# A change to a kernel

A Trainium2 kernel in Tile for eight cores. Each change is traced through the code before it is run; then its result is given, and at the end why.

## The inputs

From the reference program:

~~~python
D_MODEL = 1024
BATCH = 1
SEQ = 1024
DEPTH = 1
CTX_LEN = 256
GRID_W = 64
D_RNN = 1024
N_LRU_BLOCKS = 16
LRU_BLOCK = D_RNN // N_LRU_BLOCKS
CONV_W = 4
LRU_C = 8.0
N_HEADS = 16
HEAD_DIM = 64
D_NA = N_HEADS * HEAD_DIM
WIN_R = 8
WIN_C = 16
QBLK_C = 16
KBLK_C = 32
ROPE_BASE = 10000.0
N_EXPERTS = 16
D_EXPERT = 2048
EC_CAPACITY = 2
IN_SIZES = (D_RNN, D_RNN, D_NA, D_NA, D_NA, D_MODEL, D_MODEL)
N_IN = sum(IN_SIZES)
EPS = 1e-6
NEG_INF = -1e30
kernel_name = 'hybrid_rglru_natten_ecmoe_dit_layer'
_drawn_inputs = setup_float32
def setup_float32(seed: int = 0) -> dict:
    key = jax.random.key(0)
    ks = jax.random.split(key, 24)
    f32 = jnp.float32
    def nrm(k, shape, fan_in):
        return jax.random.normal(k, shape, f32) * (fan_in ** -0.5)
    def small(k, shape):
        return 0.02 * jax.random.normal(k, shape, f32)
    u = jax.random.uniform(ks[14], (DEPTH, 2, D_RNN), f32, minval=0.9, maxval=0.999)
    p = u ** (1.0 / LRU_C)
    lam = jnp.log(p) - jnp.log1p(-p)
    return {
        'x': jax.random.normal(ks[0], (BATCH, SEQ, D_MODEL), f32),
        'c': jax.random.normal(ks[1], (BATCH, D_MODEL), f32),
        'ctx': jax.random.normal(ks[2], (BATCH, CTX_LEN, D_MODEL), f32),
        'c_ctx': jax.random.normal(ks[3], (D_MODEL,), f32),
        'w_mod': nrm(ks[4], (DEPTH, D_MODEL, 6 * D_MODEL), D_MODEL),
        'b_mod': small(ks[5], (DEPTH, 6 * D_MODEL)),
        'w_in': nrm(ks[6], (DEPTH, D_MODEL, N_IN), D_MODEL),
        'b_in': small(ks[7], (DEPTH, N_IN)),
        'conv_w': nrm(ks[8], (DEPTH, CONV_W, D_RNN), CONV_W),
        'conv_b': small(ks[9], (DEPTH, D_RNN)),
        'lru_wa': nrm(ks[10], (DEPTH, 2, N_LRU_BLOCKS, LRU_BLOCK, LRU_BLOCK), LRU_BLOCK),
        'lru_ba': small(ks[11], (DEPTH, 2, D_RNN)),
        'lru_wi': nrm(ks[12], (DEPTH, 2, N_LRU_BLOCKS, LRU_BLOCK, LRU_BLOCK), LRU_BLOCK),
        'lru_bi': small(ks[13], (DEPTH, 2, D_RNN)),
        'lru_lambda': lam,
        'na_rpb': 0.1 * jax.random.normal(ks[15], (DEPTH, N_HEADS, 2 * WIN_R - 1, 2 * WIN_C - 1), f32),
        'w_proj_rnn': nrm(ks[16], (DEPTH, D_RNN, D_MODEL), D_RNN),
        'w_proj_na': nrm(ks[17], (DEPTH, D_NA, D_MODEL), D_NA),
        'w_out': nrm(ks[18], (DEPTH, D_MODEL, D_MODEL), D_MODEL),
        'w_router': nrm(ks[19], (DEPTH, D_MODEL, N_EXPERTS), D_MODEL),
        'w_exp_gate': nrm(ks[20], (DEPTH, N_EXPERTS, D_MODEL, D_EXPERT), D_MODEL),
        'w_exp_up': nrm(ks[21], (DEPTH, N_EXPERTS, D_MODEL, D_EXPERT), D_MODEL),
        'w_exp_down': nrm(ks[22], (DEPTH, N_EXPERTS, D_EXPERT, D_MODEL), D_EXPERT),
        'final_norm': 1.0 + small(ks[23], (D_MODEL,)),
    }
def setup_float32(seed=0):
    import zlib
    import numpy as np
    out = dict(_drawn_inputs(seed))
    spreads = {}
    factors = {'lru_ba': 22.211, 'lru_bi': 8.0, 'na_rpb': 23.407, 'final_norm': 8.725}
    for name, (base, spread) in spreads.items():
        noise = np.random.default_rng([zlib.crc32(name.encode()), seed]).standard_normal(out[name].shape)
        drawn = base * np.exp(spread * noise) if base else spread * noise
        out[name] = __import__('jax').numpy.asarray(drawn.astype(out[name].dtype))
    for name, factor in factors.items():
        out[name] = (out[name] * factor).astype(out[name].dtype)
    return out
def setup_inputs():
    return {k: jnp.asarray(v).astype(jnp.bfloat16) for k, v in setup_float32(0).items()}
~~~

## The kernel

This version passes the check below. Parts that the changes do not touch are left out, as marked.

~~~python
from contextlib import ExitStack
import ml_dtypes
import numpy as np
import concourse.bass as bass
from concourse import mybir
from concourse.libnrt import PhysicalAddress, get_dma_mask_from_physical, logical_to_physical_core_id
from concourse.kernels.custom_comms.mesh import (
    tile_mesh_allgather_device,
    tile_mesh_alltoall_device,
    tile_mesh_reducescatter_device,
)
F32 = mybir.dt.float32
BF16 = mybir.dt.bfloat16
AF = mybir.ActivationFunctionType
ALU = mybir.AluOpType
AX = mybir.AxisListType
GROUPS = [list(range(8))]
KS = (0, 8, 24, 32)
TY = (0, 1, 1, 2)
ALL3 = ("core_a", "core_b", "hbm")
def input_shard_spec():
    return {
# ... lines 23 to 36 left out
    ident = np.eye(128, dtype=np.float32)
# ... lines 38 to 75 left out
def kernel(tc, ins, outs):
    nc = tc.nc
    V, S, G, T, SP = nc.vector, nc.scalar, nc.gpsimd, nc.tensor, nc.sync
    pid = nc.partition_id()
# ... lines 80 to 85 left out
    rpb_d = nc.dram_tensor("rpb_pad", [1, 1088], BF16)
    tw_d = nc.dram_tensor("tw_scr", [16, 3 * 38 * 32], BF16)
    xg_d = nc.dram_tensor("xg_scr", [1024, 1024], BF16)
    def mms(out_ap, pairs):
        n = len(pairs)
        for i, (l, r) in enumerate(pairs):
            T.matmul(out_ap, lhsT=l, rhs=r, start=(i == 0), stop=(i == n - 1))
# ... lines 93 to 97 left out
    ):
        def psS(name="psS"):
            return PS.tile([128, 2, 512], F32, name=name, tag="S", bufs=2)
        def psM(shape, dt=F32, name="psM"):
            return PS.tile(shape, dt, name=name, tag="mm", bufs=3)
        def ps1(shape, dt=F32, name="ps1"):
            return PS.tile(shape, dt, name=name, tag="sm", bufs=1)
        def flat(ap):
            return ap.rearrange("p a b -> p (a b)")
        cnt = [0]
        def at(kb, shape, dt=BF16, name="t", bufs=None):
            cnt[0] += 1
            kw = {} if bufs is None else {"bufs": bufs, "tag": name}
            nm = f"{name}_{cnt[0]}" if bufs is None else name
            return M.tile(shape, dt, name=nm, offset=int(kb * 1024), **kw)
        SLOTS = [8 * i for i in range(8)] + [98 + 8 * i for i in range(5)] + [64 + 8 * i for i in range(4)]
        def warm(n):
            pw_ = ps1([128, 384], name="warm")
            for _ in range(n):
                T.matmul(pw_[:], lhsT=ident, rhs=cst[:], start=True, stop=True)
        def slot(i):
            return at(SLOTS[i], [128, 8, 512], name="w")
        cst = K.tile([128, 384], BF16, name="cst")
        ident = cst[:, 0:128]
        rotm = cst[:, 128:256]
        tri = cst[:, 256:384]
        prm = K.tile([128, 24], F32, name="prm")
        prm2 = K.tile([128, 6], F32, name="prm2")
        mod1 = K.tile([128, 8, 4], F32, name="mod1")
        mod2 = K.tile([128, 8, 4], F32, name="mod2")
        yrT = K.tile([128, 8, 128], BF16, name="yrT")
        ynT = K.tile([128, 8, 128], BF16, name="ynT")
        sgT = K.tile([128, 8, 256], BF16, name="sgT")
        wrt = K.tile([128, 8, 16], BF16, name="wrt")
        ones = K.tile([128, 128], BF16, name="ones")
        V.memset(ones[:], 1.0)
        if True:
            prmb = K.tile([128, 24], BF16, name="prmb")
            prmm = K.tile([128, 6], BF16, name="prmm")
            ccb = K.tile([128, 8, 2], BF16, name="ccb")
            win = at(84, [128, 8, 7, 128], name="win")
            JC = {0: (0, 0), 2: (0, 1), 4: (0, 2), 6: (0, 3), 7: (0, 4), 1: (1, 0), 3: (1, 1), 5: (1, 2)}
            xTg = at(64, [128, 8, 8, 128], name="xTg")
            xTo = at(124, [128, 8, 128], name="xTo")
            cTt = [at(80 + 2.5 * q_, [128, 5 - 2 * q_, 256], name="cT") for q_ in range(2)]
            def xT(j, c0, n):
                return xTg[:, c0 // 128:(c0 + n) // 128, j, :]
            def cT(j, c0, n):
                return cTt[JC[j][0]][:, JC[j][1], c0:c0 + n]
            xraw = [at(98 + 2 * i, [128, 1024], name="xraw") for i in range(10)]
# ... lines 148 to 166 left out
            epst = K.tile([128, 1], F32, name="epst")
            V.memset(epst[:], 1e-6)
            def xload(i):
                src = ins["x"][0, i * 128:(i + 1) * 128, :] if i < 8 else ins["ctx"][0, (i - 8) * 128:(i - 7) * 128, :]
                SP.dma_start(out=xraw[i][:], in_=src)
# ... lines 172 to 178 left out
            def wload(s):
                SP.dma_start(out=win[:, :, s, :], in_=winv[:, :, s, bass.ds(pid * 128, 128)])
# ... lines 181 to 191 left out
            cth = K.tile([128, 16], F32, name="cth")
            ccf = ccb[:].rearrange("p j v -> p (j v)")
            S.activation(out=cth[:], in_=ccf, func=AF.Tanh, scale=0.5)
            sqd = K.tile([128, 1], F32, name="sqd")
            S.activation(out=sqd[:], in_=epst[:], func=AF.Sqrt)
            V.scalar_tensor_tensor(out=cth[:], in0=cth[:], scalar=1.0, in1=ccf, op0=ALU.add, op1=ALU.mult)
            cs = K.tile([128, 8, 2], BF16, name="cs")
# ... lines 199 to 201 left out
            ss = K.tile([128, 10], F32, name="ss")
            rs = K.tile([128, 10], F32, name="rs")
            sd = K.tile([128, 10], F32, name="sd")
            def stat(src, i, eng):
                junk = at(118 + 2 * (i % 2), [128, 1024], name=f"junk{i % 2}", bufs=1)
                if eng is S:
                    S.activation(out=junk[:], in_=src[:], func=AF.Square, accum_out=ss[:, i:i + 1])
                else:
                    V.tensor_tensor_reduce(
                        out=junk[:], in0=src[:], in1=src[:], scale=1.0, scalar=0.0,
                        op0=ALU.mult, op1=ALU.add, accum_out=ss[:, i:i + 1],
                    )
            pm = ps1([128, 4], name="pm")
            mine1 = K.tile([128, 4], F32, name="mine1")
# ... lines 216 to 231 left out
            JJ = {0: 0, 2: 0, 4: 0, 6: 0, 7: 0, 1: 1, 3: 1, 5: 1}
            def mod_ev(dst, src, j, v):
                if JJ[j] == 0:
                    V.tensor_scalar(out=dst, in0=src, scalar1=mod1[:, j, 2 + v:3 + v], scalar2=mod1[:, j, v:v + 1], op0=ALU.mult, op1=ALU.add)
                else:
                    S.activation(out=dst, in_=src, func=AF.Identity, scale=mod1[:, j, 2 + v:3 + v], bias=mod1[:, j, v:v + 1])
# ... lines 238 to 268 left out
            def wtloads(tok):
                for nm in ("w_proj_rnn", "w_proj_na", "w_out"):
                    for hh in range(2):
                        wt[nm, hh] = slot(len(wt))
                        G.tensor_copy(out=wt[nm, hh][0:1, 0, 0:1], in_=tok)
                        SP.dma_start(out=wt[nm, hh][:], in_=ins[nm][0].rearrange("(j p) n -> p j n", p=128)[:, :, 512 * hh:512 * hh + 512])
                SP.dma_start(out=wrt[:], in_=ins["w_router"][0].rearrange("(j p) e -> p j e", p=128))
                loadc(0, 2)
            echunks = {}
            def eload(key, t_):
                e, part, a, b = key
                if part == "d":
                    src = ins["w_exp_down"][0, e].rearrange("(k p) d -> p k d", p=128)[:, 8 * b:8 * b + 8, 512 * a:512 * a + 512]
                else:
                    nm = "w_exp_gate" if part == "g" else "w_exp_up"
                    src = ins[nm][0, e].rearrange("(j p) f -> p j f", p=128)[:, :, 512 * a:512 * a + 512]
                SP.dma_start(out=t_[:], in_=src)
                echunks[key] = t_
# ... lines 287 to 292 left out
            CSLOT = [6, 7] + list(range(8, 17)) + list(range(0, 6)) + [6, 7] + list(range(8, 13))
            def loadc(lo, hi, tok=None):
                for n in range(lo, hi):
                    t_ = slot(CSLOT[n])
                    if tok is not None:
                        G.tensor_copy(out=t_[0:1, 0, 0:1], in_=tok)
                    eload(order[n], t_)
# ... lines 300 to 313 left out
            warm(8)
            def zmm(ps_ap, s, src, c0, n):
                o = ps_ap.rearrange("p (a b) -> p a b", b=128) if src is xT else ps_ap
                mms(o, [(win[:, j, s, :], src(j, c0, n)) for j in range(8)])
            hb = K.tile([128, 4], F32, name="hb")
            sp4 = K.tile([128, 2], F32, name="sp4")
            nsp4 = K.tile([128, 2], F32, name="nsp4")
            bq = K.tile([128, 1], F32, name="bq")
# ... lines 322 to 341 left out
            hbg = K.tile([128, 2], F32, name="hbg")
            V.tensor_scalar(out=hbg[:], in0=prm[:, 5:7], scalar1=0.5, scalar2=None, op0=ALU.mult)
            yrnn = at(193, [128, 8, 128], name="yrnn")
            gts = {}
            def zev(s, src, c0, n, dst, scale=None, bias_=None, act=False):
                p = psM([128, n], name="pz")
                zmm(p[:], s, src, c0, n)
                if s == 1 or act:
                    kw = {} if scale is None else {"scale": scale}
                    S.activation(out=dst, in_=p[:], func=AF.Identity, bias=prm[:, s:s + 1] if bias_ is None else bias_, **kw)
                elif scale is None:
                    V.tensor_scalar(out=dst, in0=p[:], scalar1=prm[:, s:s + 1], scalar2=None, op0=ALU.add)
                else:
                    V.tensor_scalar(out=dst, in0=p[:], scalar1=prm[:, s:s + 1], scalar2=scale, op0=ALU.add, op1=ALU.mult)
            def qk_a(which, c):
                nat = at(167, [128, 512], name="nat", bufs=2)
                if which == 0:
                    zev(2, xT, 512 * c, 512, nat[:], 0.125, bq[:], act=True)
                else:
                    zev(3, xT, 512 * c, 512, nat[:])
                return nat
# ... lines 363 to 379 left out
            def conv(src, s0, d0, n):
                p = psM([128, n], name="pconv")
                mms(p[:], [(dg[:, k, :], src[:, s0 + k:s0 + k + n]) for k in range(4)])
                V.tensor_scalar(out=xc[:, d0:d0 + n], in0=p[:], scalar1=prm[:, 11:12], scalar2=None, op0=ALU.add)
            def lgate(gi, d):
                g_ = at((110, 105)[gi], [128, 1280], F32 if gi == 0 else BF16, name=f"gt{gi}", bufs=2)
                p = psS("pgate")
                p2 = psM([128, 256], name="pgate2")
                for c in range(2):
                    T.matmul(p[:, c, :], lhsT=lw[:, gi * 2 + d, :], rhs=xc[:, 256 * d + 512 * c:256 * d + 512 * c + 512], start=True, stop=True)
                T.matmul(p2[:], lhsT=lw[:, gi * 2 + d, :], rhs=xc[:, 256 * d + 1024:256 * d + 1280], start=True, stop=True)
                S.activation(out=g_[:, 0:1024], in_=flat(p[:]), func=AF.Tanh, scale=0.5, bias=hb[:, gi * 2 + d:gi * 2 + d + 1])
                S.activation(out=g_[:, 1024:1280], in_=p2[:], func=AF.Tanh, scale=0.5, bias=hb[:, gi * 2 + d:gi * 2 + d + 1])
                gts[d, gi] = g_
            def coef(d):
                a_ = at(120, [128, 1280], F32, name="a_", bufs=2)
                th = at(130, [128, 1280], name="th", bufs=2)
                S.activation(out=a_[:], in_=gts[d, 0][:], func=AF.Exp, scale=nsp4[:, d:d + 1], bias=nsp4[:, d:d + 1])
                S.activation(out=th[:], in_=gts[d, 0][:], func=AF.Tanh, scale=sp4[:, d:d + 1], bias=sp4[:, d:d + 1])
                G.tensor_tensor(out=gts[d, 0][:], in0=a_[:], in1=a_[:], op=ALU.mult)
                gts[d, 2], gts[d, 3] = a_, th
            def igate(d):
                V.scalar_tensor_tensor(out=gts[d, 1][:], in0=gts[d, 1][:], scalar=1.0, in1=xc[:, 256 * d:256 * d + 1280], op0=ALU.add, op1=ALU.mult)
# ... lines 403 to 412 left out
            def maskadd(half, tys=(0, 1, 2)):
                for ty in tys:
                    (G if half == 0 else V).tensor_tensor(
                        out=bias[:, half, ty * 2:ty * 2 + 2, :], in0=bias[:, half, ty * 2:ty * 2 + 2, :],
                        in1=maskt[:, half, ty:ty + 1, :].broadcast_to([128, 2, 384]), op=ALU.add,
                    )
# ... lines 419 to 421 left out
            mine2 = K.tile([128, 4], F32, name="mine2")
            pm2 = ps1([128, 4], name="pm2")
            for q_, s in enumerate((2, 3, 4, 5)):
                mms(pm2[:, q_:q_ + 1], [(wmB[:, j, s - 2, :], cs[:, j, 0:1]) for j in range(8)])
            V.tensor_tensor(out=mine2[:], in0=pm2[:], in1=prm2[:, 2:6], op=ALU.add)
            V.tensor_scalar(out=mine2[:, 2:3], in0=mine2[:, 2:3], scalar1=1.0, scalar2=None, op0=ALU.add)
            tile_mesh_allgather_device(tc, mod2[:], mine2[:], "R p f -> S p R f", replica_groups=GROUPS)
            wtloads(mine2[0:1, 0:1])
            qk_b(1, 0, natk0)
# ... lines 431 to 445 left out
            V.scalar_tensor_tensor(out=gts[1, 3][:], in0=gts[1, 0][:], scalar=1.0, in1=gts[1, 3][:], op0=ALU.add, op1=ALU.mult)
            S.activation(out=gts[0, 3][:], in_=gts[0, 3][:], func=AF.Sqrt, scale=0.25, bias=0.0)
            zev(4, xT, 0, 512, vT[:, 0:512], act=True)
            zev(4, xT, 512, 512, vT[:, 512:1024], act=True)
            qk_b(0, 1, natq1)
            S.activation(out=gts[1, 3][:], in_=gts[1, 3][:], func=AF.Sqrt, scale=0.25, bias=0.0)
            zev(4, cT, 0, 256, vcT[:])
            V.tensor_tensor(out=gts[0, 3][:], in0=gts[0, 3][:], in1=gts[0, 1][:], op=ALU.mult)
# ... lines 454 to 463 left out
            for c in range(2):
                zmm(p[:, c, :], 0, xT, 512 * c, 512)
            S.activation(out=ygl[:], in_=flat(p[:]), func=AF.Gelu_apprx_tanh, bias=prm[:, 0:1])
            def scan(d, lo=0, hi=1280):
                a_, th, o = gts[d, 2], gts[d, 3], gts[d, 0]
                if d == 0:
                    sl_, ini = slice(lo, hi), o[:, lo - 1:lo]
                else:
                    sl_ = slice(1279 - lo, None if hi == 1280 else 1279 - hi, -1)
                    ini = o[:, 1280 - lo:1281 - lo] if lo else None
                V.tensor_tensor_scan(out=o[:, sl_], data0=a_[:, sl_], data1=th[:, sl_], initial=ini if lo else 0.0, op0=ALU.mult, op1=ALU.add)
            scan(0)
            V.tensor_tensor(out=gts[1, 3][:], in0=gts[1, 3][:], in1=gts[1, 1][:], op=ALU.mult)
            vb = at(153, [128, 4, 4, 128], name="vb")
            vcb = at(157, [128, 2, 128], name="vcb")
            pt = psM([128, 2, 128], BF16, name="ptc")
            for b in range(2):
                T.transpose(pt[:, b, :], vcT[:, 128 * b:128 * b + 128], ident)
            S.copy(out=vcb[:], in_=pt[:])
            for rb in range(4):
                pt = psM([128, 4, 128], BF16, name="ptv")
                for j in range(4):
                    T.transpose(pt[:, j, :], vw[:, j, 128 * rb:128 * rb + 128], ident)
                if rb % 2 == 0:
                    S.copy(out=vb[:, rb], in_=pt[:])
                else:
                    V.tensor_copy(out=vb[:, rb], in_=pt[:])
            gq = []
# ... lines 492 to 495 left out
            def gate_step(n):
                for _ in range(n):
                    if not gq:
                        return
                    gi, c, j = gq.pop(0)
                    if j == 0:
# ... lines 502 to 504 left out
                    if j == 7:
                        tg = at(166, [128, 512], name="tg", bufs=1)
                        S.activation(out=tg[:], in_=p[:], func=AF.Tanh, scale=0.5, bias=hbg[:, gi:gi + 1])
                        G.tensor_scalar(
                            out=sg[:, 4 * c:4 * c + 4, 128 * gi:128 * gi + 128], in0=tg[:].rearrange("p (a b) -> p a b", b=128),
                            scalar1=0.5, scalar2=0.5, op0=ALU.mult, op1=ALU.add,
                        )
            def yrnn_out():
                hs = gts[0, 2]
                G.tensor_tensor(out=hs[:, 0:1024], in0=gts[0, 0][:, 256:1280], in1=gts[1, 0][:, 0:1024], op=ALU.add)
                G.tensor_tensor(out=flat(yrnn[:]), in0=hs[:, 0:1024], in1=ygl[:], op=ALU.mult)
                tile_mesh_alltoall_device(tc, yrT[:], yrnn[:], replica_groups=GROUPS)
            st = {}
            def stA(it):
# ... lines 519 to 525 left out
                T.matmul(sc[:, 1, 0:64], lhsT=qv, rhs=kv[:, 10:12, :], start=True, stop=False)
                T.matmul(sc[:, 0, 0:320], lhsT=ident, rhs=bt[:, 0:320], start=False, stop=True)
                T.matmul(sc[:, 1, 0:64], lhsT=ident, rhs=bt[:, 320:384], start=False, stop=True)
                nm = K.tile([128, 1], F32, name="nm", tag="nm", bufs=4)
                V.tensor_reduce(out=nm[:], in_=sc[:, :, 0:320], axis=AX.XY, op=ALU.max, negate=True)
                st[it] = [sc, nm, None]
            def stE(it):
                sc, nm, _ = st[it]
                P = at(158, [128, 640], name="P", bufs=3)
                sm = K.tile([128, 1], F32, name="sm", tag="sm", bufs=4)
                S.activation(out=P[:].rearrange("p (a b) -> p a b", a=2), in_=sc[:, :, 0:320], func=AF.Exp, bias=nm[:], accum_out=sm[:])
                st[it] = [P, sm, None]
            def stB(it):
                P, sm, _ = st[it]
                pt = psM([128, 640], BF16, name="ptp")
                for b in range(5):
                    T.transpose(pt[:, 128 * b:128 * b + 128], P[:, 128 * b:128 * b + 128], ident)
                PT = at(161.75, [128, 640], name="PT", bufs=3)
                if it % 4 == 0 or (it >= 7 and it % 2 == 0):
                    V.tensor_copy(out=PT[:], in_=pt[:])
                else:
                    S.copy(out=PT[:], in_=pt[:])
                st[it][2] = PT
            def stC(it):
                half, j, h = it // 8, (it // 2) % 4, it % 2
                _, sm, PT = st[it]
                ri = K.tile([128, 1], F32, name="ri", tag="ri", bufs=4)
# ... lines 553 to 555 left out
                osb = st["osb", it // 2]
                po = psM([128, 64], name="po")
                pr = []
                for b in range(5):
                    vv = vb[:, half + b, j, 64 * h:64 * h + 64] if b < 3 else vcb[:, b - 3, 64 * h:64 * h + 64]
                    pr.append((PT[:, 128 * b:128 * b + 128], vv))
                mms(po[:], pr)
                V.tensor_scalar(out=osb[:, 64 * h:64 * h + 64], in0=po[:], scalar1=ri[:], scalar2=None, op0=ALU.mult)
            def stD(it):
                half, j = it // 8, (it // 2) % 4
                if True:
                    pt = psM([128, 128], BF16, name="pto")
                    T.transpose(pt[:], st["osb", it // 2][:], ident)
                    V.tensor_copy(out=ynr[:, 8 * half:8 * half + 8, 16 * j:16 * j + 16], in_=pt[:].rearrange("p (r c) -> p r c", c=16)[:, ::-1, ::-1])
            g1b = at(167, [128, 1024], name="g1b")
            g2b = at(169, [128, 1024], name="g2b")
            mod2b = K.tile([128, 8, 4], BF16, name="mod2b")
            wrs = K.tile([128, 8, 16], BF16, name="wrs")
            brt = K.tile([128, 16], F32, name="brt")
            def gbc(dst, s, hh):
                pb = psM([128, 512], name="pb")
                for r in range(4):
                    T.matmul(pb[:, 128 * r:128 * r + 128], lhsT=mod2b[:, 4 * hh + r, s:s + 1].broadcast_to([128, 128]), rhs=ident, start=True, stop=True)
                S.copy(out=dst[:, 512 * hh:512 * hh + 512], in_=pb[:])
            def router_prep():
                V.tensor_copy(out=mod2b[:], in_=mod2[:])
                for j in range(8):
                    V.tensor_scalar(out=wrs[:, j, :], in0=wrt[:, j, :], scalar1=mod2[:, j, 2:3], scalar2=None, op0=ALU.mult)
                pbr = psM([128, 16], name="pbr")
                mms(pbr[:], [(mod2b[:, j, 1:2].broadcast_to([128, 128]), wrt[:, j, :]) for j in range(8)])
                V.tensor_copy(out=brt[:], in_=pbr[:])
            pas = []
            def proj_rnn(mh):
                if mh == 0:
                    pas.append(psS("pa"))
                for m in range(4):
                    mms(pas[0][:, mh, 128 * m:128 * m + 128], [(wt["w_proj_rnn", mh][:, k, 128 * m:128 * m + 128], yrT[:, k, :]) for k in range(8)])
            def proj_rnn_out():
                pa = pas.pop()
                for mh in range(2):
                    ta = at(171 + 2 * mh, [128, 512], F32, name="ta")
                    V.tensor_tensor(out=ta[:].rearrange("p (a b) -> p a b", b=128), in0=pa[:, mh].rearrange("p (a b) -> p a b", b=128), in1=sgT[:, 4 * mh:4 * mh + 4, 0:128], op=ALU.mult)
                    pas.append(ta)
            extra = {
                1: lambda: scan(1, 0, 320), 2: lambda: scan(1, 320, 640), 3: lambda: scan(1, 640, 960), 4: lambda: scan(1, 960, 1280),
                6: lambda: (yrnn_out(), loadc(2, 6, yrnn[0:1, 0, 0:1])),
                16: lambda: tile_mesh_alltoall_device(tc, sgT[:], sg[:], replica_groups=GROUPS),
            }
            gsteps = [2] * 16
            for it in range(24):
# ... lines 606 to 617 left out
                if it in extra:
                    extra[it]()
            tile_mesh_alltoall_device(tc, ynT[:], yna[:], replica_groups=GROUPS)
            proj_rnn(0)
            proj_rnn(1)
            router_prep()
            proj_rnn_out()
        if True:
            xown = at(138, [128, 1024], BF16, name="xown")
            fnb = at(140, [128, 1024], BF16, name="fnb")
            identf = at(142, [128, 1153], F32, name="identf")
            iota_t = identf[:, 128:1152]
            iota_p = identf[:, 1152:1153]
            G.tensor_copy(out=xown[0:1, 0:1], in_=yna[0:1, 0, 0:1])
            SP.dma_start(out=xown[:], in_=ins["x"][0, bass.ds(pid * 128, 128), :])
            SP.dma_start(out=identf[:], in_=identf_d[:])
            loadc(6, 11, yna[0:1, 0, 0:1])
            mixT = at(147, [128, 8, 128], name="mixT")
            for mh in range(2):
                pn = psM([128, 512], name="pn")
                for m in range(4):
                    mms(pn[:, 128 * m:128 * m + 128], [(wt["w_proj_na", mh][:, k, 128 * m:128 * m + 128], ynT[:, k, :]) for k in range(8)])
                tn = at(175, [128, 512], F32, name="f5", bufs=2)
                V.tensor_tensor(out=tn[:].rearrange("p (a b) -> p a b", b=128), in0=pn[:].rearrange("p (a b) -> p a b", b=128), in1=sgT[:, 4 * mh:4 * mh + 4, 128:256], op=ALU.mult)
                V.tensor_tensor(out=flat(mixT[:, 4 * mh:4 * mh + 4, :]), in0=pas[mh][:], in1=tn[:], op=ALU.add)
            gbc(g1b, 0, 0)
            gbc(g1b, 0, 1)
            x1 = at(155, [128, 1024], F32, name="x1")
            sq = K.tile([128, 4], F32, name="sq")
            pw = K.tile([128, 1], F32, name="pw")
            V.memset(pw[:], -0.5)
            def half_sq(src, hh, col):
                junk = at(195, [128, 512], name="junk2")
                S.activation(out=junk[:], in_=src[:, 512 * hh:512 * hh + 512], func=AF.Square, accum_out=sq[:, col + hh:col + hh + 1])
            def rms_scale(col, nm):
                V.tensor_tensor(out=sq[:, col:col + 1], in0=sq[:, col:col + 1], in1=sq[:, col + 1:col + 2], op=ALU.add)
                V.tensor_scalar(out=sq[:, col:col + 1], in0=sq[:, col:col + 1], scalar1=1.0 / 1024, scalar2=1e-6, op0=ALU.mult, op1=ALU.add)
                r_ = K.tile([128, 1], F32, name=nm + "rs")
                G.tensor_tensor(out=r_[:], in0=sq[:, col:col + 1], in1=pw[:], op=ALU.pow)
                return r_
            xb = at(173, [128, 1024], name="xb")
            xhT = at(149, [128, 8, 128], name="xhT")
            xh = at(171, [128, 1024], name="xh2")
            for hh in range(2):
                hs_ = slice(512 * hh, 512 * hh + 512)
                po = psM([128, 512], name="pout")
                mms(po[:], [(mixT[:, k, :], wt["w_out", hh][:, k, :]) for k in range(8)])
                V.tensor_tensor(out=x1[:, hs_], in0=po[:], in1=g1b[:, hs_], op=ALU.mult)
                V.tensor_tensor(out=xb[:, hs_], in0=x1[:, hs_], in1=xown[:, hs_], op=ALU.add)
                half_sq(xb, hh, 0)
            for hh in range(2):
                pt = psM([128, 4, 128], BF16, name="ptx")
                for j in range(4):
                    T.transpose(pt[:, j, :], xb[:, 512 * hh + 128 * j:512 * hh + 128 * j + 128], ident)
                S.copy(out=xhT[:, 4 * hh:4 * hh + 4, :], in_=pt[:])
            r2 = rms_scale(0, "n2")
            pl = ps1([128, 16], name="pl")
            mms(pl[:], [(xhT[:, j, :], wrs[:, j, :]) for j in range(8)])
            lg = K.tile([128, 16], F32, name="lg")
            V.scalar_tensor_tensor(out=lg[:], in0=pl[:], scalar=r2[:], in1=brt[:], op0=ALU.mult, op1=ALU.add)
            lm = K.tile([128, 1], F32, name="lm")
            V.tensor_reduce(out=lm[:], in_=lg[:], axis=AX.X, op=ALU.max, negate=True)
            ex = K.tile([128, 16], F32, name="ex")
            es = K.tile([128, 1], F32, name="es")
            S.activation(out=ex[:], in_=lg[:], func=AF.Exp, bias=lm[:], accum_out=es[:])
            gbc(g2b, 3, 0)
            gbc(g2b, 3, 1)
            warm(14)
            er = K.tile([128, 1], F32, name="er")
            V.reciprocal(out=er[:], in_=es[:])
            aff = K.tile([128, 8, 2], F32, name="aff")
            V.tensor_scalar(out=flat(aff[:]), in0=ex[:], scalar1=er[:], scalar2=None, op0=ALU.mult)
            af = K.tile([128, 8, 2], F32, name="af")
            V.tensor_scalar(out=xh[:], in0=xb[:], scalar1=r2[:], scalar2=None, op0=ALU.mult)
            tile_mesh_alltoall_device(tc, af[:], aff[:], replica_groups=GROUPS)
            tile_mesh_allgather_device(tc, xg_d[:].rearrange("(r p) f -> r p f", p=128), xh[:], "R p f -> S R p f", replica_groups=GROUPS)
            V.tensor_tensor(out=x1[:], in0=x1[:], in1=xown[:], op=ALU.add)
            loadc(11, 13, af[0:1, 0, 0:1])
            xeT = [[at(159 + 2 * e + hf, [128, 4, 128], name=f"xeT{e}{hf}") for hf in range(2)] for e in range(2)]
            GT = at(163, [128, 2, 1024], name="GT")
            idxf = K.tile([128, 2], F32, name="idxf")
            idxu = [K.tile([128, 1], mybir.dt.uint32, name=f"idxu{e}") for e in range(2)]
            ye = at(171, [128, 2, 1024], name="ye")
            mo = [at(64 + 4 * dq, [128, 8, 256], name="mo") for dq in range(4)]
            mred = [at(194 + 0.5 * dq, [128, 256], name="mred") for dq in range(4)]
            abt, rkt = {}, {}
            cq = {}
            def bcast(e):
                ab = at((181, 151)[e], [128, 1024], F32, name="abc")
                for hh in range(2):
                    pb = psM([128, 512], name="pabc")
                    for r in range(4):
                        T.matmul(pb[:, 128 * r:128 * r + 128], lhsT=af[:, 4 * hh + r, e:e + 1].broadcast_to([128, 128]), rhs=identf[:, 0:128], start=True, stop=True)
                    S.copy(out=ab[:, 512 * hh:512 * hh + 512], in_=pb[:])
                abt[e] = ab
            def diag_eq(e, Qa, lo=0):
                for i in range(lo, 8):
                    G.tensor_scalar(out=Qa[:, i, :], in0=abt[e][:, 128 * i:128 * i + 128], scalar1=af[:, i, e:e + 1], scalar2=None, op0=ALU.is_equal)
                G.tensor_tensor(out=Qa[:, lo:, :], in0=Qa[:, lo:, :], in1=tri3.broadcast_to([128, 8 - lo, 128]), op=ALU.mult)
            tri3 = cst[:, 256:384].rearrange("p (o c) -> p o c", o=1)
            def rank_first():
                ab = abt[0]
                C = {}
                for i in (7, 6):
                    C[i] = at((189, 191)[i - 6], [128, 1024], name=f"C{i}")
                    s_ = slice(0, 128 * (i + 1))
                    S.activation(out=C[i][:, s_], in_=ab[:, s_], func=AF.Sign, scale=-1.0, bias=af[:, i, 0:1])
                    S.activation(out=C[i][:, s_], in_=C[i][:, s_], func=AF.Relu)
                Qa = at(193, [128, 8, 128], name="Qa0")
                Qb = at(195, [128, 3, 128], name="Qb0")
                diag_eq(0, Qa, 3)
                def cv(i):
                    if i == 6:
                        V.tensor_scalar(out=C[i][:, 896:], in0=ab[:, 896:], scalar1=af[:, i, 0:1], scalar2=None, op0=ALU.is_le)
                        return
                    C[i] = at(185, [128, 1024], name="C", bufs=2)
                    V.tensor_scalar(out=C[i][:, 128 * (i + 1):], in0=ab[:, 128 * (i + 1):], scalar1=af[:, i, 0:1], scalar2=None, op0=ALU.is_le)
                    V.tensor_scalar(out=C[i][:, 0:128 * (i + 1)], in0=ab[:, 0:128 * (i + 1)], scalar1=af[:, i, 0:1], scalar2=None, op0=ALU.is_lt)
                rk = psS("rank")
                rkt[0] = rk
                def cm(i):
                    for hh in range(2):
                        T.matmul(rk[:, hh, :], lhsT=ones[:], rhs=C[i][:, 512 * hh:512 * hh + 512], start=(i == 0), stop=(i == 5))
                def qm(i):
                    T.matmul(flat(rk[:])[:, 128 * i:128 * i + 128], lhsT=ones[:], rhs=(Qb if i < 3 else Qa)[:, i, :], start=False, stop=False)
                for i in range(4):
                    cv(i)
                    cm(i)
                cm(7)
                cv(6)
                cv(4)
                cm(4)
                cm(6)
                for i in range(3):
                    V.scalar_tensor_tensor(out=Qb[:, i, :], in0=ab[:, 128 * i:128 * i + 128], scalar=af[:, i, 0:1], in1=tri, op0=ALU.is_equal, op1=ALU.mult)
                cv(5)
                for i in range(8):
                    qm(i)
                cm(5)
            def rank_second_v(i):
# ... lines 758 to 764 left out
                if i == 0:
                    V.tensor_scalar(out=acc[:, 128:], in0=ab[:, 128:], scalar1=a_i, scalar2=None, op0=ALU.is_le)
                    V.tensor_scalar(out=acc[:, 0:128], in0=ab[:, 0:128], scalar1=a_i, scalar2=None, op0=ALU.is_lt)
                else:
                    if i < 7:
                        s_ = slice(128 * (i + 1), 1024)
                        V.scalar_tensor_tensor(out=acc[:, s_], in0=ab[:, s_], scalar=a_i, in1=acc[:, s_], op0=ALU.is_le, op1=ALU.add)
                    s_ = slice(0, 128 * (i + 1))
                    V.scalar_tensor_tensor(out=acc[:, s_], in0=ab[:, s_], scalar=a_i, in1=acc[:, s_], op0=ALU.is_lt, op1=ALU.add)
            def rank_second_mm():
                rk = psS("rank")
                rkt[1] = rk
                for hh in range(2):
                    s_ = slice(512 * hh, 512 * hh + 512)
                    T.matmul(rk[:, hh, :], lhsT=ones[:], rhs=cq["a"][:, s_], start=True, stop=False)
                    T.matmul(rk[:, hh, :], lhsT=ones[:], rhs=flat(cq["q"][:])[:, s_], start=False, stop=True)
            def pick(e):
                ab, rk = abt[e], rkt[e]
                dum = at(189, [128, 1024], name="dum")
                V.scalar_tensor_tensor(out=dum[:], in0=flat(rk[:]), scalar=iota_p, in1=iota_t, op0=ALU.is_equal, op1=ALU.mult, accum_out=idxf[:, e:e + 1])
                V.tensor_copy(out=idxu[e][:], in_=idxf[:, e:e + 1])
                xe = at(192, [128, 1024], name="xe")
                G.indirect_dma_start(xe[:], None, xg_d[:], bass.IndirectOffsetOnAxis(ap=idxu[e][:], axis=0))
                return xe
            def gates_of(e):
                V.scalar_tensor_tensor(out=GT[:, e], in0=flat(rkt[e][:]), scalar=iota_p, in1=abt[e][:], op0=ALU.is_equal, op1=ALU.mult)
            def dispatch(e, xe):
                for hf in range(2):
                    pt = psM([128, 4, 128], BF16, name="ptxe")
                    for j in range(4):
                        T.transpose(pt[:, j, :], xe[:, 512 * hf + 128 * j:512 * hf + 128 * j + 128], ident)
                    for j in range(4):
                        jj = 4 * hf + j
                        if hf == 0:
                            V.tensor_scalar(out=xeT[e][hf][:, j, :], in0=pt[:, j, :], scalar1=mod2[:, jj, 2:3], scalar2=mod2[:, jj, 1:2], op0=ALU.mult, op1=ALU.add)
                        else:
                            S.activation(out=xeT[e][hf][:, j, :], in_=pt[:, j, :], func=AF.Identity, scale=mod2[:, jj, 2:3], bias=mod2[:, jj, 1:2])
            def ffn(e, q_, hid, mid=None):
                pg = psM([128, 512], name="pg")
                pu = psM([128, 512], name="pu")
                for (pp, w) in ((pg, echunks[e, "g", q_, 0]), (pu, echunks[e, "u", q_, 0])):
                    for f in range(4):
                        mms(pp[:, 128 * f:128 * f + 128], [(w[:, j, 128 * f:128 * f + 128], xeT[e][j // 4][:, j % 4, :]) for j in range(8)])
                if mid is not None:
                    mid()
                sl = at(175, [128, 512], F32, name="f5", bufs=2)
                S.activation(out=sl[:], in_=pg[:], func=AF.Silu)
                V.tensor_tensor(out=flat(hid[:, 4 * q_:4 * q_ + 4, :]), in0=pu[:], in1=sl[:], op=ALU.mult)
            def down(e, c0, n, hid):
                pd = psM([128, n], name="pd")
                hh, o = c0 // 512, c0 % 512
                mms(pd[:], [(hid[:, k, :], echunks[e, "d", hh, k // 8][:, k % 8, o:o + n]) for k in range(16)])
                V.tensor_tensor(out=ye[:, e, c0:c0 + n], in0=pd[:], in1=g2b[:, c0:c0 + n], op=ALU.mult)
            def combine(dq):
                for i in range(8):
                    pc = psM([128, 256], name="pc")
                    mms(pc[:], [(GT[:, e, 128 * i:128 * i + 128], ye[:, e, 256 * dq:256 * dq + 256]) for e in range(2)])
                    if i % 2 == 0:
                        S.copy(out=mo[dq][:, i, :], in_=pc[:])
                    else:
                        V.tensor_copy(out=mo[dq][:, i, :], in_=pc[:])
                tile_mesh_reducescatter_device(tc, mred[dq][:], mo[dq][:], "R p S n -> S p n", replica_groups=GROUPS)
            bcast(0)
            rank_first()
            bcast(1)
            xe0 = pick(0)
            warm(12)
            gates_of(0)
            loadc(13, 17, xe0[0:1, 0:1])
            SP.dma_start(out=fnb[:], in_=ins["final_norm"][:].partition_broadcast(128))
            dispatch(0, xe0)
            hid = at(147, [128, 16, 128], name="hid")
            for q_ in range(4):
                ffn(0, q_, hid)
                for i in range(3 * q_, min(8, 3 * q_ + 3)):
                    rank_second_v(i)
                if q_ == 3:
                    rank_second_mm()
                    xe1 = pick(1)
                    gates_of(1)
                    loadc(17, 24, xe1[0:1, 0:1])
            down(0, 0, 512, hid)
            down(0, 512, 512, hid)
            dispatch(1, xe1)
            hid = at(147, [128, 16, 128], name="hid")
            for q_ in range(4):
                ffn(1, q_, hid)
            fall = at(80, [128, 7, 1024], name="fall")
            G.memset(fall[:], 0.0)
            down(1, 0, 256, hid)
            for dq in range(4):
                if dq < 3:
                    down(1, 256 * dq + 256, 256, hid)
                combine(dq)
            x2 = at(151, [128, 1024], F32, name="x2")
            sq3 = K.tile([128, 4], F32, name="sq3")
            for dq in range(4):
                hs_ = slice(256 * dq, 256 * dq + 256)
                V.tensor_tensor(out=x2[:, hs_], in0=x1[:, hs_], in1=mred[dq][:], op=ALU.add)
                junk = at(185, [128, 256], name="junk3")
                S.activation(out=junk[:], in_=x2[:, hs_], func=AF.Square, accum_out=sq3[:, dq:dq + 1])
            V.tensor_reduce(out=sq[:, 2:3], in_=sq3[:], axis=AX.X, op=ALU.add)
            V.tensor_scalar(out=sq[:, 2:3], in0=sq[:, 2:3], scalar1=1.0 / 1024, scalar2=1e-6, op0=ALU.mult, op1=ALU.add)
            r3 = K.tile([128, 1], F32, name="r3")
            G.tensor_tensor(out=r3[:], in0=sq[:, 2:3], in1=pw[:], op=ALU.pow)
            fin = at(171, [128, 1024], name="fin")
            V.scalar_tensor_tensor(out=fin[:], in0=x2[:], scalar=r3[:], in1=fnb[:], op0=ALU.mult, op1=ALU.mult)
            with tc.collective(replica_groups=GROUPS, shared_outs=[fall[:]], sems=1) as cc:
                (recv,) = cc.sems
                for arm in tc.SwitchCoreId([mybir.EngineType.Pool], n=128):
                    rank = arm.logical % 8
                    dst = PhysicalAddress.from_phys(logical_to_physical_core_id(arm.logical - rank))
                    masks = [
                        get_dma_mask_from_physical(logical_to_physical_core_id(arm.logical - rank + r), dst.phys)
                        for r in range(8)
                    ]
                    if rank == 0:
                        cc.wait_entry_barrier(synchronizes=[])
                        cc.wait_inc(recv, sum(m.bit_count() for m in masks[1:]), acquire=[fall[:]])
                    else:
                        cc.remote_dma(
                            fall[:, rank - 1, :], fin[:], remote_sem=recv, pid=dst.pnc, routing_id=dst.rid,
                            dma_engine_mask=masks[rank],
                        )
            SP.dma_start(out=out[0, 0:128, :], in_=fin[:])
            SP.dma_start(out=out[0, 128:1024, :].rearrange("(r p) d -> p r d", p=128), in_=fall[:])
~~~

## The check

Each version is built for the chip and then run in the instruction-level simulator with its race detector on. The run must end, and the outputs must be finite and agree with the reference within bounds. A version can fail by a data race, a semaphore race, a deadlock, NaN or inf, wrong values, a read of memory that it has not written, or a refusal by the build. The simulator fills memory that was never written with NaN and refuses most reads of bytes that still belong to an earlier tile. Tile gives a tile its slot at its first write; tiles of one tag take their slots in the order in which the code first writes them, while other ready work may be reordered; a deadlock over slots is found when the kernel is built.

## Change 1, to the kernel above

~~~diff
--- before.py
+++ after.py
@@ -698,8 +698,10 @@
             idxf = K.tile([128, 2], F32, name="idxf")
             idxu = [K.tile([128, 1], mybir.dt.uint32, name=f"idxu{e}") for e in range(2)]
             ye = at(171, [128, 2, 1024], name="ye")
-            mo = [at(64 + 4 * dq, [128, 8, 256], name="mo") for dq in range(4)]
-            mred = [at(194 + 0.5 * dq, [128, 256], name="mred") for dq in range(4)]
+            PC = ((0, 256), (256, 256), (512, 384), (896, 128))
+            mo = [at(64 + c0 / 64, [128, 8, n], name="mo") for c0, n in PC]
+            mred = [at(194 + 0.5 * dq, [128, 256], name="mred") for dq in range(2)]
+            rcv = [at(6 * i, [128, 8, PC[2 + i][1]], name="rcv") for i in range(2)]
             abt, rkt = {}, {}
             cq = {}
             def bcast(e):
@@ -816,13 +818,17 @@
                 mms(pd[:], [(hid[:, k, :], echunks[e, "d", hh, k // 8][:, k % 8, o:o + n]) for k in range(16)])
                 V.tensor_tensor(out=ye[:, e, c0:c0 + n], in0=pd[:], in1=g2b[:, c0:c0 + n], op=ALU.mult)
             def combine(dq):
-                for i in range(8):
-                    pc = psM([128, 256], name="pc")
-                    mms(pc[:], [(GT[:, e, 128 * i:128 * i + 128], ye[:, e, 256 * dq:256 * dq + 256]) for e in range(2)])
-                    if i % 2 == 0:
-                        S.copy(out=mo[dq][:, i, :], in_=pc[:])
+                c0, n = PC[dq]
+                g = 1 if n > 256 else 2
+                for i in range(0, 8, g):
+                    pc = psM([128, g * n], name="pc")
+                    for b in range(g):
+                        mms(pc[:, b * n:b * n + n], [(GT[:, e, 128 * (i + b):128 * (i + b) + 128], ye[:, e, c0:c0 + n]) for e in range(2)])
+                    if (i // g) % 2 == 0:
+                        S.copy(out=flat(mo[dq][:, i:i + g, :]), in_=pc[:])
                     else:
-                        V.tensor_copy(out=mo[dq][:, i, :], in_=pc[:])
+                        V.tensor_copy(out=flat(mo[dq][:, i:i + g, :]), in_=pc[:])
+            def reduce_scatter(dq):
                 tile_mesh_reducescatter_device(tc, mred[dq][:], mo[dq][:], "R p S n -> S p n", replica_groups=GROUPS)
             bcast(0)
             rank_first()
@@ -849,42 +855,71 @@
             hid = at(147, [128, 16, 128], name="hid")
             for q_ in range(4):
                 ffn(1, q_, hid)
-            fall = at(80, [128, 7, 1024], name="fall")
+            fall = at(80, [128, 7, 1026], name="fall")
             G.memset(fall[:], 0.0)
-            down(1, 0, 256, hid)
-            for dq in range(4):
-                if dq < 3:
-                    down(1, 256 * dq + 256, 256, hid)
-                combine(dq)
+            yb = at(95, [128, 1026], name="yb")
             x2 = at(151, [128, 1024], F32, name="x2")
             sq3 = K.tile([128, 4], F32, name="sq3")
-            for dq in range(4):
-                hs_ = slice(256 * dq, 256 * dq + 256)
-                V.tensor_tensor(out=x2[:, hs_], in0=x1[:, hs_], in1=mred[dq][:], op=ALU.add)
-                junk = at(185, [128, 256], name="junk3")
-                S.activation(out=junk[:], in_=x2[:, hs_], func=AF.Square, accum_out=sq3[:, dq:dq + 1])
-            V.tensor_reduce(out=sq[:, 2:3], in_=sq3[:], axis=AX.X, op=ALU.add)
-            V.tensor_scalar(out=sq[:, 2:3], in0=sq[:, 2:3], scalar1=1.0 / 1024, scalar2=1e-6, op0=ALU.mult, op1=ALU.add)
-            r3 = K.tile([128, 1], F32, name="r3")
-            G.tensor_tensor(out=r3[:], in0=sq[:, 2:3], in1=pw[:], op=ALU.pow)
+            down(1, 0, 256, hid)
+            down(1, 256, 256, hid)
+            combine(0)
+            reduce_scatter(0)
+            down(1, 512, 384, hid)
+            combine(1)
+            reduce_scatter(1)
+            down(1, 896, 128, hid)
+            def finish_piece(dq, part):
+                c0, n = PC[dq]
+                s_ = slice(c0, c0 + n)
+                V.tensor_tensor(out=x2[:, s_], in0=x1[:, s_], in1=part, op=ALU.add)
+                junk = at(185, [128, 384], name="junk3")
+                S.activation(out=junk[:, 0:n], in_=x2[:, s_], func=AF.Square, scale=1.0 / 32, accum_out=sq3[:, dq:dq + 1])
+                V.tensor_tensor(out=yb[:, s_], in0=x2[:, s_], in1=fnb[:, s_], op=ALU.mult)
+            def summed(i):
+                n = PC[2 + i][1]
+                ps = psM([128, n], name="psum")
+                mms(ps[:], [(ident, rcv[i][:, s, :]) for s in range(8)])
+                return ps[:]
+            with tc.collective(replica_groups=GROUPS, shared_outs=[rcv[0][:], rcv[1][:], fall[:]], sems=5) as cc:
+                def a2a(i):
+                    inc = cc.remote_dma_broadcast_einops(rcv[i][:], mo[2 + i][:], remote_sem=cc.sems[i], rearrange="R p S n -> S p R n")
+                    cc.wait_inc(cc.sems[i], inc, acquire=[rcv[i][:]])
+                def to_rank0(parts):
+                    for arm in tc.SwitchCoreId([mybir.EngineType.Pool], n=128):
+                        rank = arm.logical % 8
+                        dst = PhysicalAddress.from_phys(logical_to_physical_core_id(arm.logical - rank))
+                        masks = [
+                            get_dma_mask_from_physical(logical_to_physical_core_id(arm.logical - rank + r), dst.phys)
+                            for r in range(8)
+                        ]
+                        if rank == 0:
+                            cc.wait_entry_barrier(synchronizes=[])
+                        for sem, lo, hi in parts:
+                            if rank == 0:
+                                cc.wait_inc(cc.sems[sem], sum(m.bit_count() for m in masks[1:]), acquire=[fall[:, :, lo:hi]])
+                            else:
+                                cc.remote_dma(
+                                    fall[:, rank - 1, lo:hi], yb[:, lo:hi], remote_sem=cc.sems[sem], pid=dst.pnc,
+                                    routing_id=dst.rid, dma_engine_mask=masks[rank],
+                                )
+                combine(2)
+                a2a(0)
+                combine(3)
+                a2a(1)
+                finish_piece(0, mred[0][:])
+                finish_piece(1, mred[1][:])
+                finish_piece(2, summed(0))
+                to_rank0([(2, 0, 512), (3, 512, 896)])
+                V.tensor_reduce(out=sq[:, 2:3], in_=sq3[:, 0:3], axis=AX.X, op=ALU.add)
+                V.tensor_scalar(out=sq[:, 2:3], in0=sq[:, 2:3], scalar1=1e-6, scalar2=None, op0=ALU.add)
+                finish_piece(3, summed(1))
+                r3 = yb[:].bitcast(F32)[:, 512:513]
+                V.tensor_tensor(out=sq[:, 3:4], in0=sq3[:, 3:4], in1=sq[:, 2:3], op=ALU.add)
+                G.tensor_tensor(out=r3, in0=sq[:, 3:4], in1=pw[:], op=ALU.pow)
+                to_rank0([(4, 896, 1026)])
             fin = at(171, [128, 1024], name="fin")
-            V.scalar_tensor_tensor(out=fin[:], in0=x2[:], scalar=r3[:], in1=fnb[:], op0=ALU.mult, op1=ALU.mult)
-            with tc.collective(replica_groups=GROUPS, shared_outs=[fall[:]], sems=1) as cc:
-                (recv,) = cc.sems
-                for arm in tc.SwitchCoreId([mybir.EngineType.Pool], n=128):
-                    rank = arm.logical % 8
-                    dst = PhysicalAddress.from_phys(logical_to_physical_core_id(arm.logical - rank))
-                    masks = [
-                        get_dma_mask_from_physical(logical_to_physical_core_id(arm.logical - rank + r), dst.phys)
-                        for r in range(8)
-                    ]
-                    if rank == 0:
-                        cc.wait_entry_barrier(synchronizes=[])
-                        cc.wait_inc(recv, sum(m.bit_count() for m in masks[1:]), acquire=[fall[:]])
-                    else:
-                        cc.remote_dma(
-                            fall[:, rank - 1, :], fin[:], remote_sem=recv, pid=dst.pnc, routing_id=dst.rid,
-                            dma_engine_mask=masks[rank],
-                        )
+            V.tensor_scalar(out=fin[:], in0=yb[:, 0:1024], scalar1=r3, scalar2=None, op0=ALU.mult)
             SP.dma_start(out=out[0, 0:128, :], in_=fin[:])
-            SP.dma_start(out=out[0, 128:1024, :].rearrange("(r p) d -> p r d", p=128), in_=fall[:])
+            for r in range(7):
+                V.tensor_scalar(out=fall[:, r, 0:1024], in0=fall[:, r, 0:1024], scalar1=fall[:, r, :].bitcast(F32)[:, 512:513], scalar2=None, op0=ALU.mult)
+                SP.dma_start(out=out[0, 128 * r + 128:128 * r + 256, :], in_=fall[:, r, 0:1024])
~~~

### Trace

1. The diff, hunk by hunk.
 - `PC` gives four unequal column pieces. `mo` gets shapes [128,8,n] at 64 + c0/64; `mred` shrinks to two tiles; `rcv` adds two tiles at 0 and 6.
 - `combine` groups g row blocks in one PSUM tile of tag `mm`, and the reduce-scatter call moves to `reduce_scatter`.
 - `fall` grows to [128,7,1026]; `yb` [128,1026] is added at 95; the `down` and `combine` calls are reordered.
 - `finish_piece` and `summed` are new. The sum of squares uses `scale=1.0 / 32`, and the fourth piece is added afterwards.
 - One collective with five semaphores now carries two all-to-alls and three sends to rank 0. `r3` lives in the last four bytes of a `yb` row.
 - The rows are scaled at the end on VectorE, with seven output DMAs.

2. Sizes of `mo`. c0 = 0, 256, 512, 896 gives offsets 64, 68, 72, 78. Bytes per partition are 8·256·2 = 4096, 4096, 8·384·2 = 6144 and 8·128·2 = 2048, so the ranges are 64–68, 68–72, 72–78 and 78–80 KiB. They abut, and `fall` starts at 80.

3. `fall` and `yb`. `fall` takes 7·1026·2 = 14364 bytes, so it runs from 81920 to 96284. `yb` starts at 97280 and takes 2052 bytes, ending at 99332. Slot 8 starts at 98·1024 = 100352, so neither touches it. Slots 13–16 (64–96 KiB) are the places under `mo`, `fall` and the start of `yb`. `CSLOT` gives them to chunks 7–10 and to no later chunk. Their readers are `ffn` and `down` calls written above the new tiles' first writes, except possibly some `down(1, ...)` calls if `order` is unusual; `order` is left out. Tile would then order the release.

4. `rcv`. `at(6 * i, ...)` puts rcv[0] at 0–6 (6144 bytes) and rcv[1] at 6–8 (2048 bytes), all in slot 0. `CSLOT[11]` is 0 and no later entry is 0, so chunk 11 is the last earlier owner. Could a peer write here while chunk 11 is still read? Both tiles are in `shared_outs=[rcv[0][:], rcv[1][:], fall[:]]`, the form by which `fall` was already offered. All `ffn` and `down` calls stand before this `with`. The declared tile is what the entry barrier protects. This closes on that declaration.

5. Is any `rcv` byte read unwritten? The pattern is `"R p S n -> S p R n"`: source `mo` is p S n on each R, and destination `rcv` is p R n on each S. Eight sources fill indices 0–7. `summed` reads s = 0..7 after `cc.wait_inc(cc.sems[i], inc, acquire=[rcv[i][:]])`, whose count is the broadcast's own returned `inc`. The absence of a memset of `rcv` is therefore covered on every core.

6. `combine` by hand. For dq=0, n=256 and g=2: i = 0, 2, 4, 6, with `pc` 512 fp32 = 2048 bytes, one bank. Block b=0 uses columns 0–255 with two matmuls, then b=1 uses 256–511. The second block's `start` clears the whole bank's bits. The Trainium skill's page "PSUM — Partial Sum Buffer" says only bits are cleared, not data. Block 0 is already finished, so its sum stands. For dq=2, n=384 and g=1: eight trips, 1536 bytes each. For dq=3, n=128 and g=2: 1024 bytes. `flat(mo[dq][:, i:i + g, :])` is contiguous with g·n elements, equal to `pc`.

7. `down` slices. `down(1, 512, 384)` has hh=1, o=0, columns 0–383; `down(1, 896, 128)` has hh=1, o=384, columns 384–511. Each lies within one 512-wide chunk. Together with 0–255 and 256–511, `ye[:, 1]` is full. combine(0) reads 0–255, combine(1) 256–511, combine(2) 512–895 and combine(3) 896–1023, each after its `down`. `ye[:, 0]` was filled by the first expert.

8. PSUM slots. Tag `mm` has three. Each `pc`, `pd` and `psum` tile has one evacuating reader that needs no later `mm` tile. `summed(0)` waits on remote data, but combine(3) precedes it in the code, so neither of the core's own all-to-all sends needs a slot behind it. No slot cycle follows.

9. The norm. Square(x/32) summed gives x²/1024. `sq3[:, 0:3]` is reduced after pieces 0, 1, 2; 1e-6 is added; then `in0=sq3[:, 3:4], in1=sq[:, 2:3]` completes the mean. Columns 2 and 3 of `sq` are otherwise unused; `half_sq(xb, hh, 0)` touches 0 and 1. `pow` with -0.5 runs on GpSimd over SBUF operands only. The `part` operand from PSUM is the only PSUM input of its VectorE add, with `x1` in SBUF. The output x2·fnb is rounded to bf16 once more before the multiply by r3, a relative error of order 2^-9.

10. The `bitcast` views. 1026 bf16 make 513 fp32; element 512 is bytes 2048–2051. In `fall`, row r starts at r·2052, a multiple of 4; r=6 gives 12312 + 2048, ending at 14364. Both views are 4-byte aligned, which satisfies the Trainium skill's operand-start rule on "SBUF — State Buffer". Each [128,1] fp32 scalar is legal beside a bf16 stream.

11. Does sending r3 through a bf16 view make a NaN? `cc.remote_dma(fall[:, rank - 1, lo:hi], yb[:, lo:hi], ...)` with lo=896, hi=1026 carries the two halves of an fp32. The low half may have a bf16 exponent of all ones, about one in 256. Source and destination share a dtype, so no cast occurs and the bits are copied. The only arithmetic reader takes the fp32 view, and outputs use columns 0–1023. Only a scan of transported halves as bf16 values would object; no line shows one. This remains a risk.

12. Ordering of `yb`. Sends 2 and 3 read 0–511 and 512–895, after finish_piece 0, 1, 2 wrote those columns. finish_piece(3) writes 896–1023 and `r3` writes 1024–1025, disjoint bytes. Send 4 reads 896–1025 after both. Every sent byte is written.

13. Semaphores. a2a uses sems 0 and 1; parts use 2, 3, 4, so five in all. Each has one waiting count. Rank 0 waits for the sum of masks 1..7, and ranks 1..7 each send one DMA per part with `masks[rank]`. Counts of different parts cannot mix. `cc.wait_entry_barrier(synchronizes=[])` is reached twice by rank 0; whether a repeated call is accepted is in the builder, unseen.

14. Can rank 0 block itself? In the first `to_rank0` its Pool waits for sems 2 and 3. The peers need their `summed(0)`, which needs rank 0's a2a(0) send, written earlier. The second call needs peers' `r3`, which needs a2a(1) from rank 0, also written earlier. If the wait were moved ahead of a2a(1), parts 2 and 3 still would not need it. No cycle appears.

15. The tail. On rank 0 the three acquires cover columns 0–1025 of `fall`. VectorE then multiplies each row in place, input and output at identical addresses, while the scalar at 1024–1025 is not overwritten. On other ranks `G.memset(fall[:], 0.0)` makes every row 0·0, finite. Row r goes to out rows 128(r+1) onward, matching `rank - 1`. `fin` at 171–173 lies on `ye`, whose last reads are in combine(3), and Tile orders that.

16. Weighing. Shapes, banks, column ranges, counts and ownership close on printed lines. The riskiest new access is the bf16 transport of r3 in step 11, closed by the fp32 read `fall[:, r, :].bitcast(F32)[:, 512:513]`. The repeated entry-barrier call is second. Neither is a shown fault, so the forecast is a pass with that reserve.

Verdict before the run: it passes the check (chance of passing: 66 in 100).

### Result

The version produced NaN or inf.

~~~text
concourse.bass_interp.WorkerFailure: Worker process crashed during simulation: 5 (exit code 1)
Worker 5 raised bass_rust.NonfiniteError: yb_198_2402 has 1 nan elements, 0.006009615384615385%
~~~

## Trying a fix

Step 11 found it: 1 NaN among 128·130 = 16640 elements, 0.006009615384615385%, is `yb[:, 896:1026]` read as bf16 by worker 5's last send. One half of an fp32 `r3` has a NaN's bits. The repair must send finite bf16 values: rounded `r3` and its remainder.

~~~diff
--- before.py
+++ after.py
@@ -914,12 +914,16 @@
                 V.tensor_scalar(out=sq[:, 2:3], in0=sq[:, 2:3], scalar1=1e-6, scalar2=None, op0=ALU.add)
                 finish_piece(3, summed(1))
-                r3 = yb[:].bitcast(F32)[:, 512:513]
+                r3 = K.tile([128, 1], F32, name="r3")
                 V.tensor_tensor(out=sq[:, 3:4], in0=sq3[:, 3:4], in1=sq[:, 2:3], op=ALU.add)
-                G.tensor_tensor(out=r3, in0=sq[:, 3:4], in1=pw[:], op=ALU.pow)
+                G.tensor_tensor(out=r3[:], in0=sq[:, 3:4], in1=pw[:], op=ALU.pow)
+                V.tensor_copy(out=yb[:, 1024:1025], in_=r3[:])
+                V.tensor_tensor(out=yb[:, 1025:1026], in0=r3[:], in1=yb[:, 1024:1025], op=ALU.subtract)
                 to_rank0([(4, 896, 1026)])
             fin = at(171, [128, 1024], name="fin")
-            V.tensor_scalar(out=fin[:], in0=yb[:, 0:1024], scalar1=r3, scalar2=None, op0=ALU.mult)
+            V.tensor_scalar(out=fin[:], in0=yb[:, 0:1024], scalar1=r3[:], scalar2=None, op0=ALU.mult)
+            rf = at(173, [128, 7, 1], F32, name="rf")
+            V.tensor_tensor(out=rf[:], in0=fall[:, :, 1024:1025], in1=fall[:, :, 1025:1026], op=ALU.add)
             SP.dma_start(out=out[0, 0:128, :], in_=fin[:])
             for r in range(7):
-                V.tensor_scalar(out=fall[:, r, 0:1024], in0=fall[:, r, 0:1024], scalar1=fall[:, r, :].bitcast(F32)[:, 512:513], scalar2=None, op0=ALU.mult)
+                V.tensor_scalar(out=fall[:, r, 0:1024], in0=fall[:, r, 0:1024], scalar1=rf[:, r, :], scalar2=None, op0=ALU.mult)
                 SP.dma_start(out=out[0, 128 * r + 128:128 * r + 256, :], in_=fall[:, r, 0:1024])
~~~

Columns 1024 and 1025 now hold finite bf16 numbers whose fp32 sum keeps about sixteen bits of `r3`, so every send is finite. The sizes and counts of the sends stay. `r3` takes the K space it had before the change, and `rf` lies on `ye` at 173, which is finished after `combine(3)`. A fault at rank 0, in the second entry barrier or in the tail, may still be hidden. Chance of passing: 85 in 100.

The patched version passed the check.

The run confirms that finite bf16 parts pass; the patched version was not run on a chip. The values sent really change, so this is more than a quieter view. "must" is too strong: a separate fp32 send of `r3` would also do. The patch gives up the exact fp32 scale for the rows that ranks 1 to 7 send to rank 0, and adds three small VectorE operations, two of them before the last send. No other printed send carries fp32 halves.

## Why change 1 failed

The rule comes from the message: the simulator tests an operand in the dtype of the view through which it is read, even for a plain copy. Before the change `fin` was scaled on its own core and sent as true bf16 values, and `r3` stayed in an F32 tile.

The skill's DMA page calls the default operation memcpy and a cast a transfer between differing dtypes. On a chip nothing is harmed (not run): only the checker objects.

The trace in hindsight. Step 11 reached the place and then let it go: "Only a scan of transported halves as bf16 values would object; no line shows one." The stated check already lists NaN or inf as a failure, and the step's own "about one in 256" was never multiplied by 128 rows and seven senders. At about 3.5 expected bad halves, a clean run has a chance of roughly 3 %. Step 16 then took the fp32 read on rank 0 as closing it, although the objection arises at the sender's bf16 operand.

Step 14 also errs: "its Pool waits for sems 2 and 3". By default `cc.wait_inc` only declares a count, executes nothing and holds no engine; this core's later accesses of the `acquire` buffers wait. These waits do not hold Pool, so the step's conclusion survives. The repeated entry-barrier call feared in steps 13 and 16 also stands in the patched version, which passed.

To carry over. When a change packs an fp32 scalar into a bf16 tile and copies it through the bf16 view, treat the low half as arbitrary bits that the simulator can read as NaN, and multiply the one-in-256 chance by every row and sender.
